# A change to a kernel

A Trainium2 kernel in raw Bass. Each change is traced through the code before it is run; then its result is given, and at the end why.

## The inputs

From the reference program:

~~~python
D_MODEL = 1024
BATCH = 1
SEQ = 256
DEPTH = 2
HEAD_DIM = 64
NSA_HEADS = 8
NSA_GROUPS = 2
CMP_BLOCK = 32
CMP_STRIDE = 16
CMP_HIDDEN = 256
SEL_BLOCK = 64
SEL_TOPK = 8
NSA_WINDOW = 512
SWA_HEADS = 8
SWA_GROUPS = 2
SWA_WINDOW = 128
FOX_HEADS = 8
FOX_GATE_BIAS = 3.0
Q_BLOCK = 128
REL_BUCKETS = 32
REL_MAX_DIST = 128
D_FF = 2816
N_BRANCH = 3
LN_EPS = 1e-5
DN_ALPHA = (2 * DEPTH) ** 0.25
DN_BETA = (8 * DEPTH) ** -0.25
W_A = NSA_HEADS * HEAD_DIM
KV_A = NSA_GROUPS * HEAD_DIM
W_B = SWA_HEADS * HEAD_DIM
KV_B = SWA_GROUPS * HEAD_DIM
W_C = FOX_HEADS * HEAD_DIM
D_IN = W_A + 6 * KV_A + 3 * NSA_HEADS + W_B + 2 * KV_B + 3 * W_C + FOX_HEADS
N_MIXERS = 2
SSD_D_INNER = 2 * D_MODEL
SSD_HEAD_DIM = 64
SSD_N_HEADS = SSD_D_INNER // SSD_HEAD_DIM
SSD_N_GROUPS = 4
SSD_HEADS_PER_GROUP = SSD_N_HEADS // SSD_N_GROUPS
SSD_D_STATE = 128
SSD_D_CONV = 4
SSD_CHUNK = 128
SSD_CONV_DIM = SSD_D_INNER + 2 * SSD_N_GROUPS * SSD_D_STATE
ATT_HEAD_DIM = 64
ROPE_THETA = 500000.0
def setup_inputs(seed=0):
    out = dict(first_inputs(seed))
    for name, value in second_inputs(seed + 1).items():
        if name != "x":
            out[name + "_2"] = value
    return out
def setup_inputs(seed=0):
    import zlib
    import numpy as np
    out = dict(_drawn_inputs(seed))
    spreads = {}
    factors = {'cmp_pe_k': 28.302,
     'cmp_pe_v': 5.167,
     'swa_sinks': 7.675,
     'fox_b_f': 39.64,
     'b_gate': 51.826,
     'ssd_conv_b_2': 3.151,
     'ssd_d_2': 30.103,
     'ssd_norm_w_2': 5.033,
     'moe_b_router_group_2': 18.366,
     'moe_b_router_expert_2': 6.492}
    for name, (base, spread) in spreads.items():
        noise = np.random.default_rng([zlib.crc32(name.encode()), seed]).standard_normal(out[name].shape)
        drawn = base * np.exp(spread * noise) if base else spread * noise
        out[name] = jnp.asarray(drawn.astype(out[name].dtype))
    for name, factor in factors.items():
        out[name] = (out[name] * factor).astype(out[name].dtype)
    return out
~~~

## The kernel

This version passes the check below. Parts that the changes do not touch are left out, as marked.

~~~python
from contextlib import ExitStack
import numpy as np
import concourse.bass as bass
from concourse import mybir
F32 = mybir.dt.float32
F32R = mybir.dt.float32r
I32 = mybir.dt.int32
ALU = mybir.AluOpType
ACT = mybir.ActivationFunctionType
AX = mybir.AxisListType.X
P = 128
D = 1024
S = 256
KT = D // P
TT = S // P
DEPTH = 2
HD = 64
SCALE = HD ** -0.5
NEG = -1e30
D_FF = 2816
CHUNK = 256
EXPERTS = 32
HIDDEN = 512
ALPHA = (2 * DEPTH) ** 0.25
LN_EPS = 1e-5
NC_CMP = 15
RING = 12
SLOT = 2048
AHEAD = RING - 2
# ... lines 30 to 35 stand in the diff
SLOTS = 64
class Signal:
    def __init__(self, sem, credit=0):
        self.sem = sem
        self.base = credit
        self.issued = credit
    def one(self):
        self.issued += 1
        return 1
    def at(self, n):
        return self.base + n
class Chain:
    def __init__(self, sem):
        self.sem = sem
        self.n = 0
    def link(self, eng, ins):
        self.n += 1
        ins.then_inc(self.sem, 1)
        eng.wait_ge(self.sem, self.n)
class WeightStream:
# ... lines 56 to 62 left out
        self.issued = RING
# ... lines 64 to 76 left out
    def issue(self, sp, upto):
        for pos in range(self.issued, min(upto, len(self.loads))):
# ... lines 79 to 81 left out
            for into, src in self.loads[pos]:
                sp.dma_start(into(self.slot(pos)), src).then_inc(self.landed[pos % RING], 16)
        self.issued = max(self.issued, upto)
# ... lines 85 to 118 left out
class Core:
    def __init__(self, nc, ctx, a, out):
# ... lines 121 to 125 left out
        def sb(name, shape):
            return ctx.enter_context(nc.sbuf_tensor(name, shape, F32))
        self.ring = sb("ring", [P, RING, SLOT])
        self.x = sb("x_rows", [P, TT, D])
        self.xT = sb("xT", [P, KT, S])
        self.norm = sb("norm_params", [P, 2, D])
        self.E = sb("bias_tiles", [P, 17 * 384])
        self.ident = sb("ident", [P, P])
        self.ones = sb("ones", [P, P])
# ... lines 135 to 140 stand in the diff
        self.scratch = nc.dram_tensor("bias_scratch", [16, 512], F32, kind="Internal").ap()
        self.slots_dram = nc.dram_tensor("slots_scratch", [DEPTH, EXPERTS, S], F32, kind="Internal").ap()
        self.over = ctx.enter_context(nc.sbuf_tensor("slots_overrun", [1, 1], I32))
        self.lent = 0
        self.open_arena()
        ctx.callback(self.close_arena)
        self.gates_dram = nc.dram_tensor("gates_scratch", [DEPTH, EXPERTS, S], F32, kind="Internal").ap()
        self.small = self.counted("small_loads_landed")
# ... lines 149 to 151 left out
        self.norm_loaded = self.counted("norm_params_landed")
        self.hid_full = self.counted("hidden_products_full")
        self.sg_full = self.counted("silu_full")
# ... lines 155 to 160 stand in the diff
        self.w_split = self.counted("weight_parts_ready")
        self.units_done = self.counted("weight_unit_products_done", credit=UNITS)
        self.h_hi = self.counted("hidden_upper_part_ready")
        self.x_new = self.counted("x_rows_ready")
        self.xT_ps = self.counted("xT_in_psum")
# ... lines 166 to 177 left out
        self.mix = self.counted("mixer_rows_ready")
# ... lines 179 to 187 left out
        self.dve_chain = Chain(ctx.enter_context(nc.semaphore("vector_chain")))
        self.act_chain = Chain(ctx.enter_context(nc.semaphore("scalar_chain")))
        self.dense = [DenseCounts(self, l) for l in range(DEPTH)]
        self.packed = [PackedCounts(self, l) for l in range(DEPTH)]
        landed = [ctx.enter_context(nc.semaphore(f"weights_landed_{n}")) for n in range(RING)]
        used = ctx.enter_context(nc.semaphore("weights_used"))
# ... lines 194 to 200 stand in the diff
        self.lent += 1
    def counted(self, name, credit=0):
        s = Signal(self.ctx.enter_context(self.nc.semaphore(name)), credit)
        self.counts.append(s)
        return s
    def next_stage(self):
        for s in self.counts:
            s.base = s.issued
# ... lines 209 to 215 stand in the diff
        self.etaken += n
        assert self.etaken <= 17 * 384
        return v
def window(view, offset, dims):
    return bass.AP(view.tensor, view.offset + offset, [view.ap[0]] + dims)
def setup_stage(c):
    nc, a, ps = c.nc, c.a, c.ps
    c.taken = 0
# ... lines 224 to 228 left out
    s = c.stream
    with nc.Block() as block:
        @block.sync
# ... lines 232 to 237 stand in the diff
            sp.dma_start(E_v[:, 16, :], a["c_causal"]).then_inc(c.small.sem, 16)
            sp.dma_start(c.tri[:, :, :], a["c_tri"]).then_inc(c.small.sem, 16)
            sp.dma_start(c.tiny[:, 0:2], a["c_cols"]).then_inc(c.small.sem, 16)
            s.issue(sp, RING + AHEAD)
        @block.scalar
        def _(act):
            act.wait_ge(c.setup_dve.sem, 2)
# ... lines 245 to 251 stand in the diff
                    m = pe.transpose(ps[:, 2 * t + k // 4, (k % 4) * P:(k % 4 + 1) * P],
                                     c.x[:, t, k * P:(k + 1) * P], c.ident[:, :])
            m.then_inc(c.setup_pe.sem, 1)
        @block.vector
        def _(dve):
            dve.memset(c.ones[:, :], 1.0)
            dve.memset(c.zeros[:, :], 0.0)
            dve.memset(c.tiny[:, 2:3], 0.0).then_inc(s.used, RING)
            dve.memset(c.tiny[:, 3:4], 0.0).then_inc(c.h_full.sem, 4)
            dve.memset(c.tiny[:, 8:9], 0.0).then_inc(c.units_done.sem, UNITS)
            dve.memset(c.tiny[:, 4:8], 0.0).then_inc(c.setup_dve.sem, 1)
            dve.wait_ge(c.setup_pe.sem, 1)
            dve.tensor_tensor(brow[0:16, :], ps[0:16, 7, :], bmask[0:16, :], ALU.add).then_inc(c.setup_dve.sem, 1)
            dve.wait_ge(c.setup_pe.sem, 2)
            for t in range(TT):
# ... lines 267 to 273 stand in the diff
    def __init__(self, c, chunks, source):
        self.chunks = chunks
        self.source = source
        self.loops = chunks // BODY
        self.tail = chunks % BODY
        self.pad = c.stream.align()
        self.pos = len(c.stream.loads)
        for n in range(3 * chunks):
            c.stream.add(source(n % RING, n // RING))
def issue_mlp(s, sp, mlp):
    p0 = mlp.pos
    s.issue(sp, p0 + RING)
    if mlp.loops > 1:
        with sp.Fori(1, mlp.loops) as i:
            for q in range(RING):
                sp.wait_ge(s.used, i * RING + (p0 + q - RING + 1))
                into, src = mlp.source(q, i)
                sp.dma_start(into(s.slot(q)), src).then_inc(s.landed[q], 16)
    s.issued = max(s.issued, p0 + RING * mlp.loops)
# ... lines 293 to 297 left out
def flip_bias_stage(c):
    c.taken = 0
# ... lines 300 to 302 left out
    with c.nc.Block() as block:
        @block.sync
        def _(sp):
            sp.dma_start(flip, c.a["c_flip"]).then_inc(c.small.sem, 16)
        @block.tensor
        def _(pe):
            pe.wait_ge(c.bias_landed.sem, 16)
            pe.wait_ge(c.small.sem, c.small.at(16))
            for h in range(N_TILES):
                if h >= 8:
                    sig = (c.aux_dve, c.aux_act)[h % 2]
                    pe.wait_ge(sig.sem, sig.at(h // 2 - 3))
                pe.matmul(c.ps[:, h % 8, 0:384], flip, E_v[:, h, :], start=True, stop=True).then_inc(c.aux_pe.sem, c.aux_pe.one())
        @block.vector
        def _(dve):
            for h in range(0, N_TILES, 2):
                dve.wait_ge(c.aux_pe.sem, c.aux_pe.at(h + 1))
                dve.tensor_copy(E_v[:, h, :], c.ps[:, h % 8, 0:384]).then_inc(c.aux_dve.sem, c.aux_dve.one())
        @block.scalar
        def _(act):
            for h in range(1, N_TILES, 2):
                act.wait_ge(c.aux_pe.sem, c.aux_pe.at(h + 1))
                act.activation(E_v[:, h, :], c.ps[:, h % 8, 0:384], ACT.Copy).then_inc(c.aux_act.sem, c.aux_act.one())
    c.small.issued += 16
    c.next_stage()
def mlp_stage(c, mlp, load_norm, load_first=None):
    c.close_arena()
    with ExitStack() as scope:
        def sb(name, shape, dtype=F32R):
            return scope.enter_context(c.nc.sbuf_tensor(f"{name}_{c.lent}", shape, dtype))
        w_parts = [[sb(f"weight_{part}_{b}", [P, UNIT]) for part in ("upper", "lower")] for b in range(UNITS)]
        x_parts = [sb(f"x_{part}", [P, KT, S]) for part in ("upper", "lower")]
        h_parts = [sb(f"hidden_{part}", [P, 2, S]) for part in ("upper", "lower")]
        hid = [sb(f"hidden_{b}", [P, S], F32) for b in range(2)]
        sg = [sb(f"silu_{b}", [P, S], F32) for b in range(2)]
        mlp_programs(c, mlp, load_norm, load_first, w_parts, x_parts, h_parts, hid, sg)
    c.open_arena()
PARTS = ((0, 0), (1, 0), (0, 1))
def mlp_programs(c, mlp, load_norm, load_first, w_parts, x_parts, h_parts, hid, sg):
    nc, ps, s = c.nc, c.ps, c.stream
    p0 = mlp.pos
    slots0 = [s.value[p0 + q] for q in range(RING)]
    TURN = 2 * BODY
    def units(n):
        order = ((0, 0), (1, 0), (0, 1), (1, 1), (2, 0), (2, 1))
# ... lines 348 to 351 left out
    def part(b, which, slot):
        v = w_parts[b][which][:, :]
# ... lines 354 to 361 left out
    with nc.Block() as block:
        @block.sync
        def _(sp):
            if load_first:
                load_first(c, sp)
            issue_mlp(s, sp, mlp)
        @block.tensor
        def _(pe):
# ... lines 370 to 373 left out
            def chunk(i, n):
                for u, (slot, half, b) in enumerate(units(n)):
                    pe.wait_ge(c.w_split.sem, i * 6 * BODY + c.w_split.at(6 * n + u + 1))
                    w = [part(b, which, slot) for which in range(2)]
                    if u < 4:
# ... lines 379 to 381 left out
                        for k in range(KT):
                            for of_w, of_x in PARTS:
                                mm = pe.matmul(ps[:, 4 + m % 4, u % 2 * S:(u % 2 + 1) * S], w[of_w][:, k, :],
                                               x_parts[of_x][:, k, :], start=(k == 0 and (of_w, of_x) == PARTS[0]),
                                               stop=(k == KT - 1 and (of_w, of_x) == PARTS[-1]))
# ... lines 387 to 393 left out
                    mm.then_inc(c.units_done.sem, 1)
            pe.wait_ge(c.x_split.sem, c.x_split.at(4))
# ... lines 396 to 404 stand in the diff
                        act.wait_ge(s.landed[slot], i * 16 + slots0[slot])
                    act.wait_ge(c.units_done.sem, i * 6 * BODY + c.units_done.at(6 * n + u - UNITS + 1))
                    act.activation(part(b, 0, slot), source(slot, half), ACT.Copy).then_inc(c.w_hi.sem, 1)
# ... lines 408 to 411 left out
                    act.activation(sg[m % 2][:, :], ps[:, 4 + m % 4, 0:S], ACT.Silu).then_inc(c.sg_full.sem, 1)
            for part_k in range(4):
# ... lines 414 to 419 stand in the diff
                for u, (slot, half, b) in enumerate(units(n)):
                    dve.wait_ge(c.w_hi.sem, i * 6 * BODY + c.w_hi.at(6 * n + u + 1))
                    dve.tensor_tensor(part(b, 1, slot), source(slot, half), part(b, 0, slot).bitcast(F32),
                                      ALU.subtract).then_inc(c.w_split.sem, 1)
                for j in range(2):
# ... lines 425 to 432 left out
                    dve.tensor_tensor(h_parts[1][:, j, :], hid[m % 2][:, :], h_parts[0][:, j, :].bitcast(F32),
                                      ALU.subtract).then_inc(c.h_full.sem, 1)
            for part_k in range(4):
                k = slice(2 * part_k, 2 * part_k + 2)
                dve.wait_ge(c.x_hi.sem, c.x_hi.at(part_k + 1))
                dve.tensor_tensor(x_parts[1][:, k, :], c.xT[:, k, :], x_parts[0][:, k, :].bitcast(F32),
                                  ALU.subtract).then_inc(c.x_split.sem, 1)
            bodies(dve, chunk)
    for sig in (c.sg_full, c.h_full, c.h_hi):
        sig.issued += 2 * mlp.chunks
    for sig in (c.w_hi, c.w_split, c.units_done):
        sig.issued += 6 * mlp.chunks
    c.x_hi.issued += 4
    c.x_split.issued += 4
    c.next_stage()
def norm_loader(c, gamma, beta):
    def load(act):
        act.dma_start(c.norm[:, 0, :], gamma.partition_broadcast(P)).then_inc(c.norm_loaded.sem, 16)
        act.dma_start(c.norm[:, 1, :], beta.partition_broadcast(P)).then_inc(c.norm_loaded.sem, 16)
# ... lines 452 to 500 stand in the diff
                for t in range(TT):
                    pe.wait_ge(c.x_new.sem, c.x_new.at(t + 1))
# ... lines 503 to 512 stand in the diff
        self.copy = copy
        self.engine = engine
        self.needs = needs
        self.frees = frees
def run_projections(c, groups, pe=None, act=None, dve=None, banks=(4, 5, 6, 7), owed=0):
    s = c.stream
# ... lines 519 to 547 left out
def settle(c, pe, owed):
    if owed:
        pe.drain().then_inc(c.stream.used, owed)
# ... lines 551 to 556 left out
def feature_tiles(c, pos, cols, dst, engine, frees=0):
# ... lines 558 to 561 left out
    def __init__(self, q, k, nk, bias, values, extra=None, sink=None):
# ... lines 563 to 565 left out
        self.bias = bias
# ... lines 567 to 569 left out
def attention_stage(c, units, raw, nm, lsum, before=None):
    nc, ps, s = c.nc, c.ps, c.stream
    n = len(units)
    norm = c.norm[:, :, :].rearrange("p k n -> p (k n)")
# ... lines 574 to 582 left out
    with nc.Block() as block:
        @block.tensor
        def _(pe):
            for step in range(n + 3):
# ... lines 587 to 609 left out
                if 0 <= u < n:
# ... lines 611 to 615 left out
                    for slot, k0, col in blocks(u):
                        last = seen[slot] + 1 == sum(1 for b in blocks(u) if b[0] == slot)
# ... lines 618 to 622 left out
        def _(dve):
            ch = c.dve_chain
            for step in range(n + 4):
                u = step
                if u < n:
# ... lines 628 to 632 left out
                    ins = dve.scalar_tensor_tensor(sv, lay(u, ps[:, u % 2, :]), SCALE, un.bias, ALU.mult, ALU.add)
                    ins.then_inc(c.s_ready.sem, c.s_ready.one())
                    dve.wait_ge(c.s_ready.sem, c.s_ready.at(u + 1))
                    ch.link(dve, dve.tensor_reduce(mx[u % 2], sv, AX, ALU.max))
                    if un.sink is not None:
                        ins = dve.tensor_scalar(nm[:, u, :], mx[u % 2], -1.0, un.sink, ALU.mult, ALU.min)
                    else:
                        ins = dve.tensor_scalar(nm[:, u, :], mx[u % 2], -1.0, None, ALU.mult)
                    ins.then_inc(c.nm_ready.sem, c.nm_ready.one())
# ... lines 642 to 647 left out
        def _(act):
            for step in range(n + 2):
                u = step
                if u < n:
                    act.wait_ge(c.nm_ready.sem, c.nm_ready.at(u + 1))
                    sv = lay(u, sb_s[u % 3])
                    for slot in range(2):
                        ins = act.activation(sv[:, slot, :], sv[:, slot, :], ACT.Exp, bias=nm[:, u, slot:slot + 1],
                                             accum_out=lsum[:, u, slot:slot + 1])
                    ins.then_inc(c.p_ready.sem, c.p_ready.one())
# ... lines 658 to 667 left out
def transpose_mix(c, rows, outT, n):
# ... lines 669 to 677 left out
    def scalar(act):
        for g in range(n // 2):
            act.wait_ge(c.mixT_ps.sem, c.mixT_ps.at(g + 1))
            act.activation(outT[:, 2 * g:2 * g + 2, :], c.ps[:, 4 + g % 4, :].rearrange("p (f n) -> p f n", f=2),
                           ACT.Copy).then_inc(c.mixT.sem, c.mixT.one())
    return tensor, scalar
class MixPlan:
    def __init__(self, c, l):
        s, a = c.stream, c.a
        w = a["w_in"][l]
        def pair(c0, i):
            def part(g, h):
                lo, src = (2 * h + g) * HD, c0 + 256 * g + (2 * i + h) * HD
# ... lines 691 to 718 left out
    c.taken = 0
# ... lines 720 to 743 left out
def mix_projection_stage(c, plan, b, l):
# ... lines 745 to 764 left out
    def value_rows(pos, i):
        w = cols8(s.slot(pos))
        return Group(lambda bank: [[(bank[:, t * S:(t + 1) * S], c.xT[:, k, t * P:(t + 1) * P], w[:, k, :])
                                    for k in range(KT)] for t in range(TT)],
# ... lines 769 to 771 left out
    gf = Group(lambda bank: [[(bank[:, t * 32:(t + 1) * 32], c.xT[:, k, t * P:(t + 1) * P], wgf[:, k, 0:32])
                              for k in range(KT)] for t in range(TT)],
# ... lines 774 to 778 left out
              + [straight_tiles(plan.kc[i], b["kT"][:, 3 + 2 * i:5 + 2 * i, :]) for i in range(2)]
              + [value_rows(plan.vc[i], i) for i in range(2)] + [gf])
    with nc.Block() as block:
# ... lines 782 to 787 stand in the diff
            settle(c, pe, owed)
        @block.scalar
        def _(act):
            for dst, src in ((b["pe"], a["c_pe"][l]), (b["bf"], a["fox_b_f"][l].partition_broadcast(P)),
                             (b["sinks"], a["swa_sinks"][l].partition_broadcast(P)), (b["bgate"], a["c_bgate"][l])):
                act.dma_start(dst, src).then_inc(c.small.sem, 16)
            run_projections(c, groups, act=act)
        @block.vector
        def _(dve):
            run_projections(c, groups, dve=dve)
    c.small.issued += 64
    c.next_stage()
def mix_small_stage(c, plan, b):
    nc, s, ps = c.nc, c.stream, c.ps
    z2, hidT, hrow = b["z2"], b["hidT"], b["hrow"]
    zc = window(b["raw"], 0, [[16 * 2 * NC_CMP, 2], [2 * NC_CMP, 16], [1, 2 * NC_CMP]])
    with nc.Block() as block:
        @block.sync
        def _(sp):
            s.issue(sp, plan.proj_end + AHEAD)
# ... lines 808 to 843 left out
        def _(act):
# ... lines 845 to 847 left out
            act.activation(b["lt"][:, 1, :, :], b["lt"][:, 1, :, :], ACT.Ln, bias=c.ones[:, 0:1]).then_inc(c.aux_act.sem, c.aux_act.one())
            act.wait_ge(c.aux_pe.sem, c.aux_pe.at(1))
            for v in range(2):
                r = slice(64 * v, 64 * v + 2 * NC_CMP)
                ins = act.activation(hrow[r, :], ps[r, 4 + v, 0:CHUNK], ACT.Gelu_apprx_tanh)
            ins.then_inc(c.aux_act.sem, c.aux_act.one())
            act.wait_ge(c.aux_pe.sem, c.aux_pe.at(3))
            act.activation(hidT, ps[:, 4:6, 0:64].rearrange("p v (j n) -> p v j n", j=2)[:, :, :, 0:2 * NC_CMP],
                           ACT.Copy).then_inc(c.aux_act.sem, c.aux_act.one())
# ... lines 857 to 859 left out
        def _(dve):
            ch = c.dve_chain
            dve.wait_ge(c.small.sem, c.small.at(0))
            for v in range(2):
                ins = dve.tensor_tensor(window(b["raw"], v * 16 * 2 * NC_CMP, [[2 * NC_CMP, 16], [NC_CMP, 2], [1, NC_CMP]]),
                                        window(z2, v * 2 * P, [[1, 16], [P, 2], [8, NC_CMP]]),
                                        window(b["pe"], v * 16, [[1, 16], [0, 2], [0, NC_CMP]]), ALU.add)
            ins.then_inc(c.aux_dve.sem, c.aux_dve.one())
            for t in range(TT):
                ins = dve.tensor_tensor(b["lt"][:, 0, t, :], b["gf"][:, t, 24:32], b["bf"], ALU.add)
# ... lines 870 to 882 left out
def mix_units(c, b):
    def bias(h):
# ... lines 885 to 913 left out
def mix_combine_stage(c, b):
    nc = c.nc
    raw, nm, lsum, es, G = b["raw"], b["nm"], b["lsum"], b["es"], b["G"]
    rows = c.arena[:, 0:2 * 1536].rearrange("p (s n) -> p s n", s=2)
    outT_v = raw[:, 0:24, :, :].rearrange("p u s d -> p (u s d)").rearrange("p (f n) -> p f n", f=12)
    tensor, scalar = transpose_mix(c, rows, outT_v, 12)
    with nc.Block() as block:
        @block.vector
        def _(dve):
            ch = c.dve_chain
            dve.tensor_tensor(es, nm[:, 24:32, :], spread(b["sinks"], 2), ALU.subtract).then_inc(c.aux_dve.sem, c.aux_dve.one())
# ... lines 925 to 929 left out
            for br, col in ((0, 1), (1, 2), (2, 0)):
                gv = bass.AP(G.tensor, G.offset + col, [G.ap[0], [3, 8], [24, 2]])
                ins = dve.tensor_tensor(lsum[:, 8 * br:8 * br + 8, :], lsum[:, 8 * br:8 * br + 8, :], gv, ALU.mult)
# ... lines 933 to 943 left out
            dve.tensor_tensor(head_rows(0), head_rows(0), raw[:, 8:16, :, :], ALU.add).then_inc(c.mix.sem, c.mix.one())
        @block.scalar
        def _(act):
            act.wait_ge(c.aux_dve.sem, c.aux_dve.at(1))
            act.activation(es, es, ACT.Exp).then_inc(c.aux_act.sem, c.aux_act.one())
            scalar(act)
        @block.tensor
        def _(pe):
            pe.wait_ge(c.mix.sem, c.mix.at(1))
            tensor(pe)
# ... lines 954 to 956 left out
    nc, s, ps = c.nc, c.stream, c.ps
# ... lines 958 to 962 left out
        def _(sp):
            s.issue(sp, plan.end + AHEAD)
# ... lines 965 to 1001 left out
        def _(act):
            load_norm(act)
            for g in range(24):
                act.wait_ge(c.proj_full.sem, c.proj_full.at(g + 1))
                if g >= 2:
                    act.wait_ge(c.merged.sem, c.merged.at(g - 1))
                act.activation(sgm[g % 2], ps[:, 4 + g % 4, 0:S], ACT.Sigmoid, bias=b["bgate"][:, g:g + 1]
                               ).then_inc(c.gate_act.sem, c.gate_act.one())
        @block.vector
        def _(dve):
            ch = c.dve_chain
            for g in range(24):
                br, f = g // 8, g % 8
                dve.wait_ge(c.gate_act.sem, c.gate_act.at(g + 1))
                out = ps[:, 4 + g % 4, S:2 * S]
                if br == 0:
                    dve.tensor_tensor(mT[:, f, :], out, sgm[g % 2], ALU.mult).then_inc(c.merged.sem, c.merged.one())
                else:
                    tmp = tmps[g % 2]
                    dve.wait_ge(c.merged.sem, c.merged.at(g - 1))
                    ch.link(dve, dve.tensor_tensor(tmp, out, sgm[g % 2], ALU.mult))
                    dve.tensor_tensor(mT[:, f, :], mT[:, f, :], tmp, ALU.add).then_inc(c.merged.sem, c.merged.one())
# ... lines 1024 to 1041 left out
def ssd_mixer(c, plan, load_norm):
    nc, s, ps, a = c.nc, c.stream, c.ps, c.a
    c.taken = 0
# ... lines 1045 to 1059 left out
    rstd = c.take(S)
# ... lines 1061 to 1066 left out
    def z_group(i):
# ... lines 1068 to 1070 left out
        return Group(lambda bank: [[(bank[:, j * S:(j + 1) * S], w[:, k, j * P:(j + 1) * P], c.xT[:, k, :])
                                    for k in range(KT)] for j in range(2)], copy, "act", (plan.z[i],), 1)
    with nc.Block() as block:
        @block.sync
        def _(sp):
            for dst, src in ((cols[:, 0:152], a["c_ssd"]), (dtb, a["ssd_dt_bias_2"][0].partition_broadcast(P)),
# ... lines 1077 to 1082 stand in the diff
            for g in range(8 + 24):
                is_z = g < 8
                bank = 4 + g % 4
# ... lines 1086 to 1123 left out
        def _(act):
            for g in range(8):
                act.wait_ge(c.proj_full.sem, c.proj_full.at(g + 1))
                act.activation(zT[:, 2 * g:2 * g + 2, :], ps[:, 4 + g % 4, :].rearrange("p (j n) -> p j n", j=2),
                               ACT.Silu).then_inc(c.by_act.sem, c.by_act.one())
            for i in range(24):
                act.wait_ge(c.by_dve.sem, c.by_dve.at(i + 1))
                act.activation(xbc[:, i, :], conv[i % 2], ACT.Silu).then_inc(c.aux_act.sem, c.aux_act.one())
        @block.vector
        def _(dve):
            ch = c.dve_chain
            dve.wait_ge(c.small.sem, c.small.at(48))
            for i in range(24):
# ... lines 1137 to 1141 left out
                for k in (2, 1, 0):
                    d = 3 - k
                    ins = dve.scalar_tensor_tensor(y[:, d:S], u[:, 0:S - d], conv_w[:, i, k:k + 1], y[:, d:S], ALU.mult, ALU.add)
                    if k:
                        ch.link(dve, ins)
                ins.then_inc(c.by_dve.sem, c.by_dve.one())
# ... lines 1148 to 1152 left out
    with nc.Block() as block:
        @block.scalar
        def _(act):
            ch = c.act_chain
            act.wait_ge(c.aux_dve.sem, c.aux_dve.at(1))
            ch.link(act, act.activation(dt1, dt1, ACT.Exp, scale=-1.0))
            act.activation(alog, alog, ACT.Exp).then_inc(c.aux_act.sem, c.aux_act.one())
            act.activation(dt1, dt1, ACT.Ln, bias=c.ones[:, 0:1]).then_inc(c.aux_act.sem, c.aux_act.one())
# ... lines 1161 to 1204 left out
    with nc.Block() as block:
# ... lines 1206 to 1224 left out
        def _(dve):
            ch = c.dve_chain
            for step in range(NH + 3):
# ... lines 1228 to 1240 left out
                if h >= 0 and h % 2 == 1:
                    i = h // 2
                    dve.wait_ge(c.o_ps.sem, c.o_ps.at(h + 1))
                    ins = dve.scalar_tensor_tensor(xbc[:, i, :], xbc[:, i, :], dskip[:, i:i + 1], ps[:, 2 + i % 2, 0:S], ALU.mult, ALU.add)
                    ins.then_inc(c.o_raw.sem, c.o_raw.one())
# ... lines 1246 to 1248 left out
        def _(act):
            for h in range(NH):
                act.wait_ge(c.s_ready.sem, c.s_ready.at(h + 1))
                if h >= 2:
                    act.wait_ge(c.p_ready.sem, c.p_ready.at(h - 1))
                act.activation(dec[h % 2], diff[h % 2], ACT.Exp).then_inc(c.pt_ready.sem, c.pt_ready.one())
    c.next_stage()
    with nc.Block() as block:
        @block.sync
        def _(sp):
            s.issue(sp, plan.end + AHEAD)
        @block.scalar
        def _(act):
            load_norm(act)
            for i in range(16):
                act.activation(xbc[:, i, :], zT[:, i, :], ACT.Square).then_inc(c.aux_act.sem, c.aux_act.one())
            for g in range(PG):
                act.wait_ge(c.stat.sem, c.stat.at(g + 1))
                act.activation(diff[0][:, 0:S], diff[1][:, 0:S], ACT.Sqrt).then_inc(c.std.sem, c.std.one())
        @block.tensor
        def _(pe):
# ... lines 1270 to 1274 left out
            for r in range(8):
                pe.wait_ge(c.mix.sem, c.mix.at(r // 2 + 1))
# ... lines 1277 to 1286 left out
        def _(dve):
            ch = c.dve_chain
            for g in range(PG):
                dve.wait_ge(c.aux_pe.sem, c.aux_pe.at(g + 1))
                if g:
                    dve.wait_ge(c.std.sem, c.std.at(g))
                dve.tensor_scalar(diff[1][:, 0:S], ps[:, 4 + g, 0:S], 1.0 / 512, 1e-5, ALU.mult, ALU.add).then_inc(c.stat.sem, c.stat.one())
                dve.wait_ge(c.std.sem, c.std.at(g + 1))
                ch.link(dve, dve.reciprocal(rstd, diff[0][:, 0:S]))
                for i in range(4):
                    k = 4 * g + i
                    ins = dve.scalar_tensor_tensor(zT[:, k, :], zT[:, k, :], norm_w[:, k:k + 1], rstd, ALU.mult, ALU.mult)
                ins.then_inc(c.mix.sem, c.mix.one())
# ... lines 1300 to 1314 left out
def router_stage(c, plan, l):
    nc, s, ps, a = c.nc, c.stream, c.ps, c.a
    c.taken = EXPERTS * S
# ... lines 1318 to 1324 left out
    bias = c.take(36)
# ... lines 1326 to 1332 left out
    gT = c.take(S)
    def over(v, t_step, n):
        return bass.AP(v.tensor, v.offset, [v.ap[0], [t_step, 2], [0, n]])
    with nc.Block() as block:
        @block.sync
        def _(sp):
            sp.dma_start(bias[:, 0:4], a["moe_b_router_group_2"][l].partition_broadcast(P)).then_inc(c.small.sem, 16)
            sp.dma_start(bias[:, 4:36], a["moe_b_router_expert_2"][l].partition_broadcast(P)).then_inc(c.small.sem, 16)
            sp.dma_start(first, a["c_first"]).then_inc(c.small.sem, 16)
            sp.dma_start(iota, a["c_iota"]).then_inc(c.small.sem, 16)
            s.issue(sp, plan.router_end + AHEAD)
            sp.wait_ge(c.aux_dve.sem, c.aux_dve.at(7))
# ... lines 1345 to 1350 stand in the diff
            w = cols8(s.slot(plan.router))
            for t in range(TT):
                for k in range(KT):
                    m = pe.matmul(ps[:, 4, t * 64:t * 64 + 36], c.xT[:, k, t * P:(t + 1) * P], w[:, k, 0:36],
                                  start=(k == 0), stop=(k == KT - 1))
# ... lines 1356 to 1369 left out
        def _(act):
            act.wait_ge(c.aux_dve.sem, c.aux_dve.at(1))
            act.activation(eg, eg, ACT.Exp).then_inc(c.aux_act.sem, c.aux_act.one())
            act.wait_ge(c.aux_dve.sem, c.aux_dve.at(3))
            act.activation(sc[:, 5, :], sc[:, 5, :], ACT.Exp).then_inc(c.aux_act.sem, c.aux_act.one())
        @block.vector
        def _(dve):
# ... lines 1377 to 1385 left out
            dve.wait_ge(c.small.sem, c.small.at(64))
# ... lines 1387 to 1391 left out
            dve.tensor_tensor(eg, lg[:, :, 0:4], over(sc[:, 0, :], 1, 4), ALU.subtract).then_inc(c.aux_dve.sem, c.aux_dve.one())
            do(dve.tensor_scalar(og, og, 1.0, -NEG, ALU.subtract, ALU.mult))
            for t in range(TT):
                ins = dve.tensor_tensor(e32[:, t, :].rearrange("p (g n) -> p g n", g=4), lg[:, t, 4:36].rearrange("p (g n) -> p g n", g=4),
# ... lines 1396 to 1404 left out
            dve.tensor_tensor(sc[:, 5, :], sc[:, 0, :], sc[:, 3, :], ALU.subtract).then_inc(c.aux_dve.sem, c.aux_dve.one())
# ... lines 1406 to 1425 left out
    c.taken = kept
    return slots, iota
def experts_stage(c, mlp, l, load_norm, slots, iota):
    nc, ps, s = c.nc, c.ps, c.stream
# ... lines 1430 to 1445 left out
    c.taken = start
# ... lines 1447 to 1466 left out
    with nc.Block() as block:
        @block.sync
        def _(sp):
            issue_mlp(s, sp, mlp)
# ... lines 1471 to 1573 left out
        def _(act):
            load_norm(act)
            def spread_loads(parts, sem):
                for dst, src in parts:
                    act.dma_start(dst, src).then_inc(sem, 16)
            def packed():
# ... lines 1580 to 1584 left out
                def tokens_out(count):
                    act.wait_ge(K.gathered, count)
                    act.activation(xe, ps[:, 4:6, :].rearrange("p b (k n) -> p (b k) n", k=4), ACT.Copy).then_inc(K.xe_full, 1)
                tokens_out(1)
                with act.Fori(0, TURNS) as i:
# ... lines 1590 to 1593 left out
                    act.activation(hT, ps[:, 6, :].rearrange("p (j n) -> p j n", j=4), ACT.Copy).then_inc(K.hT_full, 1)
                    tokens_out(i + 2)
                    act.wait_ge(s.used, i * RING + (p0 + RING))
                    act.activation(y[:, 512:D], ps[:, 6, :], ACT.Copy).then_inc(K.y_full[1], 1)
# ... lines 1598 to 1655 left out
def dilated_mixer(c, plan, load_norm):
    nc, s, ps, a = c.nc, c.stream, c.ps, c.a
    c.taken = 0
# ... lines 1659 to 1684 left out
    def v_group(g, i):
        pos = plan.qkv[g * 6 + 4 + i]
        w = cols8(s.slot(pos))
        return Group(lambda bank: [[(bank[:, t * S:(t + 1) * S], c.xT[:, k, t * P:(t + 1) * P], w[:, k, :])
                                    for k in range(KT)] for t in range(TT)],
# ... lines 1690 to 1694 left out
    with nc.Block() as block:
        @block.sync
        def _(sp):
# ... lines 1698 to 1703 stand in the diff
            settle(c, pe, owed)
        @block.scalar
        def _(act):
            run_projections(c, groups, act=act)
            act.wait_ge(c.aux_dve.sem, c.aux_dve.at(2))
            act.activation(sinT, sinT, ACT.Sin)
            act.activation(cosT, cosT, ACT.Sin)
        @block.vector
        def _(dve):
            ch = c.dve_chain
            dve.wait_ge(c.small.sem, c.small.at(48))
            ch.link(dve, dve.tensor_copy(ang, pos_i))
            ch.link(dve, dve.tensor_scalar(ang, ang, c.tiny[:, 1:2], None, ALU.mult))
            for out, shift in ((sinT, 0.0), (cosT, 0.25)):
                ch.link(dve, dve.tensor_scalar(turns, ang, 1.0 / TWO_PI, shift, ALU.mult, ALU.add))
                ch.link(dve, dve.tensor_scalar(turns, turns, MAGIC, None, ALU.add))
                ch.link(dve, dve.tensor_scalar(turns, turns, MAGIC, None, ALU.subtract))
                ch.link(dve, dve.scalar_tensor_tensor(red, turns, -C1, ang, ALU.mult, ALU.add))
                ch.link(dve, dve.scalar_tensor_tensor(red, turns, -C2, red, ALU.mult, ALU.add))
                ch.link(dve, dve.scalar_tensor_tensor(red, turns, -C3, red, ALU.mult, ALU.add))
                ch.link(dve, dve.tensor_scalar(red, red, shift * TWO_PI, 3.1415925, ALU.add, ALU.min))
                dve.tensor_scalar(out, red, -3.1415925, None, ALU.max).then_inc(c.aux_dve.sem, c.aux_dve.one())
    c.small.issued += 48
    c.next_stage()
    with nc.Block() as block:
        @block.tensor
        def _(pe):
            for i in range(24):
                if i >= 4:
                    pe.wait_ge(c.by_dve.sem, c.by_dve.at(i - 3))
                pe.matmul(ps[:, 4 + i % 4, 0:S], rotm, qk[:, i, :], start=True, stop=True).then_inc(c.aux_pe.sem, c.aux_pe.one())
        @block.vector
        def _(dve):
            ch = c.dve_chain
            for i in range(24):
                dve.wait_ge(c.aux_pe.sem, c.aux_pe.at(i + 1))
                ins = dve.tensor_tensor(rot[:, (i % 2) * S:(i % 2 + 1) * S], ps[:, 4 + i % 4, 0:S], sinT, ALU.mult)
                ins.then_inc(c.by_dve.sem, c.by_dve.one())
                ch.link(dve, dve.tensor_tensor(qk[:, i, :], qk[:, i, :], cosT, ALU.mult))
                dve.tensor_tensor(qk[:, i, :], qk[:, i, :], rot[:, (i % 2) * S:(i % 2 + 1) * S], ALU.add)
# ... lines 1744 to 1751 left out
    c.taken = base_taken
    attention_stage(c, units, raw, nm, lsum)
    c.taken = base_taken
# ... lines 1755 to 1757 left out
    rows = c.take(1024).rearrange("p (s n) -> p s n", s=2)
# ... lines 1759 to 1762 left out
    with nc.Block() as block:
        @block.sync
        def _(sp):
            s.issue(sp, plan.end + AHEAD)
        @block.vector
        def _(dve):
# ... lines 1769 to 1773 left out
            for g in range(3):
                ins = dve.tensor_tensor(w[:, g, :], top, nmv[:, g, :], ALU.subtract)
            ins.then_inc(c.aux_dve.sem, c.aux_dve.one())
# ... lines 1777 to 1781 left out
            for g in range(3):
                ins = dve.tensor_tensor(w[:, g, :], w[:, g, :], den, ALU.mult)
            do(ins)
            hr = rows.rearrange("p s (h d) -> p h s d", h=8)
            for g in range(3):
                rg = raw[:, 8 * g:8 * g + 8, :, :]
                ins = dve.tensor_tensor(hr if g == 0 else rg, rg, spread(w[:, g, :].rearrange("p (u s) -> p u s", s=2), HD), ALU.mult)
            do(ins)
            do(dve.tensor_tensor(raw[:, 8:16, :, :], raw[:, 8:16, :, :], raw[:, 16:24, :, :], ALU.add))
            dve.tensor_tensor(hr, hr, raw[:, 8:16, :, :], ALU.add).then_inc(c.mix.sem, c.mix.one())
        @block.scalar
        def _(act):
            load_norm(act)
            act.wait_ge(c.aux_dve.sem, c.aux_dve.at(1))
            act.activation(w, w, ACT.Exp).then_inc(c.aux_act.sem, c.aux_act.one())
            scalar(act)
        @block.tensor
        def _(pe):
            pe.wait_ge(c.mix.sem, c.mix.at(1))
# ... lines 1801 to 1830 left out
        for l, (ffn1, mix, ffn2) in enumerate(plans):
# ... lines 1832 to 1862 left out
        norm_stage(c, 1.0, last=True)
# ... lines 1864 to 1869 left out
def constants():
# ... lines 1871 to 1894 left out
    p = np.arange(P) % 64
    k["c_cols"] = np.stack([(np.arange(P) >= 31).astype(f), np.where(p < 16, inv[p % 8], 0).astype(f)], 1)
    k["c_iota"] = np.concatenate([np.tile(np.arange(SLOTS, dtype=f), (P, 1)), (np.arange(P) % SLOTS)[:, None].astype(f)], 1)
    first = np.concatenate([8 - np.arange(4), 64 - np.arange(32)]).astype(f)
    k["c_first"] = np.tile(first, (P, 1))
# ... lines 1900 to 1905 left out
           "moe_w_up_2", "moe_w_down_2"]
def lay_out(inputs):
# ... lines 1908 to 1913 stand in the diff
    nw = np.asarray(inputs["ssd_norm_w_2"])[0].reshape(16, P).T
    dsk = np.repeat(np.asarray(inputs["ssd_d_2"])[0], HD).reshape(16, P).T
    arrays["c_ssd"] = np.ascontiguousarray(np.concatenate([cw, cbias, nw, dsk], 1))
    arrays.update(constants())
    return arrays
def kernel(**inputs):
# ... lines 1920 to 1922 left out
    arrays = lay_out(inputs)
    a = {n: nc.dram_tensor(f"in_{n}", v.shape, mybir.dt.from_np(v.dtype), kind="ExternalInput").ap() for n, v in arrays.items()}
# ... lines 1925 to 1928 left out
~~~

## The check

Each version is built for the chip and then run in the instruction-level simulator with its race detector on. The run must end, and the outputs must be finite and agree with the reference within bounds. A version can fail by a data race, a semaphore race, a deadlock, NaN or inf, wrong values, a read of memory that it has not written, or a refusal by the build. The simulator fills memory that was never written with NaN and refuses most reads of bytes that still belong to an earlier tile.

## Change 1, to the kernel above

~~~diff
--- before.py
+++ after.py
@@ -30,6 +30,8 @@
 BODY = 4
 UNITS = 4
 UNIT = SLOT // 2
+ARENA = 14440
+NORMS = 10
 SSD_T = 16
 XBC_T = 24
 N_UNITS = 40
@@ -135,6 +137,8 @@
         self.zeros = sb("zeros", [P, 512])
         self.tri = sb("tri", [P, TT, S])
         self.tiny = sb("tiny", [P, 64])
+        self.normT = sb("norm_params_transposed", [P, NORMS * 2 * KT])
+        self.norms_done = 0
         self.taken = 0
         self.etaken = 0
         self.ps = ctx.enter_context(nc.psum_tensor("ps", [P, 8, 512], F32))
@@ -155,6 +159,9 @@
         self.h_full = self.counted("hidden_full", credit=4)
         self.stat = self.counted("variance_ready")
         self.std = self.counted("std_ready")
+        self.rstd = self.counted("norm_scales_ready")
+        self.rows = self.counted("rows_scaled")
+        self.rows_pending = 0
         self.x_hi = self.counted("x_upper_parts_ready")
         self.x_split = self.counted("x_parts_ready")
         self.w_hi = self.counted("weight_upper_part_ready")
@@ -194,7 +201,7 @@
         self.stream = WeightStream(self.ring, landed, used)
     def open_arena(self):
         self.arena_scope = ExitStack()
-        self.arena = self.arena_scope.enter_context(self.nc.sbuf_tensor(f"arena_{self.lent}", [P, 14600], F32))
+        self.arena = self.arena_scope.enter_context(self.nc.sbuf_tensor(f"arena_{self.lent}", [P, ARENA], F32))
         self.taken = 0
     def close_arena(self):
         self.arena_scope.close()
@@ -209,7 +216,7 @@
     def take(self, n):
         v = self.arena[:, self.taken:self.taken + n]
         self.taken += n
-        assert self.taken <= 14600, self.taken
+        assert self.taken <= ARENA, self.taken
         return v
     def etake(self, n):
         v = self.E[:, self.etaken:self.etaken + n]
@@ -232,6 +239,7 @@
         def _(sp):
             sp.dma_start(c.x[:, :, :], a["x"][0].rearrange("(t p) n -> p t n", p=P)).then_inc(c.small.sem, 16)
             sp.dma_start(c.ident[:, :], a["c_ident"]).then_inc(c.small.sem, 16)
+            sp.dma_start(c.normT[:, :], a["c_norms"]).then_inc(c.small.sem, 16)
             sp.dma_start(rb[0:32, :], a["rel_bias"]).then_inc(c.small.sem, 16)
             sp.dma_start(onehot[0:32, :], a["c_onehot"]).then_inc(c.small.sem, 16)
             sp.dma_start(bmask[0:16, :], a["c_bmask"]).then_inc(c.small.sem, 16)
@@ -245,7 +253,7 @@
             act.dma_start(c.scratch, brow[0:16, :]).then_inc(c.stored.sem, 16)
         @block.tensor
         def _(pe):
-            pe.wait_ge(c.small.sem, 16 * 8)
+            pe.wait_ge(c.small.sem, 16 * 9)
             pe.matmul(ps[0:16, 7, :], rb[0:32, :], onehot[0:32, :], start=True, stop=True).then_inc(c.setup_pe.sem, 1)
             for t in range(TT):
                 for k in range(KT):
@@ -267,7 +275,7 @@
                 m = dve.tensor_copy(c.xT[:, :, t * P:(t + 1) * P],
                                     ps[:, 2 * t:2 * t + 2, :].rearrange("p b (k n) -> p (b k) n", k=4))
             m.then_inc(c.setup_dve.sem, 1)
-    c.small.issued += 128
+    c.small.issued += 144
     c.stored.issued += 16
     c.next_stage()
 class Mlp:
@@ -396,9 +404,11 @@
             bodies(pe, chunk)
             for b in range(4):
                 pe.matmul(ps[:, b, 0:1], c.zeros[0:1, 0:P], c.zeros[0:1, 0:1], start=False, stop=True)
+        @block.gpsimd
+        def _(pool):
+            finish_rows(c, pool)
         @block.scalar
         def _(act):
-            load_norm(act)
             def chunk(i, n):
                 for u, (slot, half, b) in enumerate(units(n)):
                     if half == 0:
@@ -414,6 +424,7 @@
                 k = slice(2 * part_k, 2 * part_k + 2)
                 act.activation(x_parts[0][:, k, :], c.xT[:, k, :], ACT.Copy).then_inc(c.x_hi.sem, 1)
             bodies(act, chunk)
+            load_norm(act)
         @block.vector
         def _(dve):
             def chunk(i, n):
@@ -452,49 +463,73 @@
         c.norm_loaded.issued += 32
     return load
 def norm_stage(c, weight, last=False):
-    nc, ps, s = c.nc, c.ps, c.stream
+    nc, ps = c.nc, c.ps
     c.taken = 0
     stats = c.take(2 * 2 * 6).rearrange("p (t h n) -> p t h n", t=2, h=2)
     mv = c.take(4).rearrange("p (t n) -> p t n", t=2)
-    rstd = c.take(4).rearrange("p (t n) -> p t n", t=2)
+    st = c.take(8).rearrange("p (t n) -> p t n", t=2)
+    gT = c.normT[:, c.norms_done * 2 * KT:(c.norms_done + 1) * 2 * KT]
+    c.norms_done += 1
+    def out_of_psum(t, k):
+        return c.xT[:, k, t * P:(t + 1) * P], ps[:, 4 + 2 * t + k // 4, (k % 4) * P:(k % 4 + 1) * P]
     with nc.Block() as block:
         @block.sync
         def _(sp):
             if last:
                 for t in range(TT):
-                    sp.wait_ge(c.x_new.sem, c.x_new.at(t + 1))
+                    sp.wait_ge(c.mix.sem, c.mix.at(t + 1))
                     sp.dma_start(c.out[0, t * P:(t + 1) * P, :], c.x[:, t, :]).then_inc(c.stored.sem, 16)
                 sp.wait_ge(c.stored.sem, c.stored.at(32))
         @block.vector
         def _(dve):
             ch = c.dve_chain
-            for t in range(TT):
+            def sums(t):
                 ch.link(dve, dve.scalar_tensor_tensor(c.x[:, t, :], c.x[:, t, :], ALPHA / weight,
                                                       ps[:, 2 * t:2 * t + 2, :].rearrange("p b n -> p (b n)"),
                                                       ALU.mult, ALU.add))
+            def variance(t):
                 for half in range(2):
                     ins = dve.bn_stats(stats[:, t, half, :], c.x[:, t, half * 512:(half + 1) * 512])
                 ch.link(dve, ins)
                 ch.link(dve, dve.bn_aggr(mv[:, t, :], stats[:, t, :, :].rearrange("p h n -> p (h n)")))
-                dve.tensor_scalar(rstd[:, t, 0:1], mv[:, t, 1:2], LN_EPS / weight ** 2, None, ALU.add).then_inc(c.stat.sem, c.stat.one())
+                dve.tensor_scalar(st[:, t, 0:1], mv[:, t, 1:2], LN_EPS / weight ** 2, None, ALU.add).then_inc(c.stat.sem, c.stat.one())
+            def scales(t):
+                dve.wait_ge(c.std.sem, c.std.at(t + 1))
+                ch.link(dve, dve.reciprocal(st[:, t, 2:3], st[:, t, 1:2]))
+                dve.scalar_tensor_tensor(st[:, t, 3:4], mv[:, t, 0:1], -1.0, st[:, t, 2:3], ALU.mult, ALU.mult
+                                         ).then_inc(c.rstd.sem, c.rstd.one())
+            sums(0)
+            variance(0)
+            sums(1)
+            scales(0)
+            variance(1)
+            scales(1)
             for t in range(TT):
-                dve.wait_ge(c.std.sem, c.std.at(t + 1))
-                ch.link(dve, dve.reciprocal(rstd[:, t, 0:1], rstd[:, t, 1:2]))
-                ch.link(dve, dve.tensor_scalar(c.x[:, t, :], c.x[:, t, :], mv[:, t, 0:1], rstd[:, t, 0:1], ALU.subtract, ALU.mult))
-                if t == 0:
-                    dve.wait_ge(c.norm_loaded.sem, c.norm_loaded.at(0))
-                ch.link(dve, dve.tensor_tensor(c.x[:, t, :], c.x[:, t, :], c.norm[:, 0, :], ALU.mult))
-                dve.tensor_tensor(c.x[:, t, :], c.x[:, t, :], c.norm[:, 1, :], ALU.add).then_inc(c.x_new.sem, c.x_new.one())
+                if last:
+                    dve.wait_ge(c.x_new.sem, c.x_new.at(t + 1))
+                    if t == 0:
+                        dve.wait_ge(c.norm_loaded.sem, c.norm_loaded.at(0))
+                    ch.link(dve, dve.tensor_tensor(c.x[:, t, :], c.x[:, t, :], c.norm[:, 0, :], ALU.mult))
+                    dve.tensor_tensor(c.x[:, t, :], c.x[:, t, :], c.norm[:, 1, :], ALU.add).then_inc(c.mix.sem, c.mix.one())
+                else:
+                    dve.wait_ge(c.xT_ps.sem, c.xT_ps.at(2 * t + 1))
+                    for k in range(4):
+                        dst, src = out_of_psum(t, k)
+                        dve.tensor_scalar(dst, src, gT[:, k:k + 1], gT[:, KT + k:KT + k + 1], ALU.mult, ALU.add)
         @block.scalar
         def _(act):
             for t in range(TT):
                 act.wait_ge(c.stat.sem, c.stat.at(t + 1))
-                act.activation(rstd[:, t, 1:2], rstd[:, t, 0:1], ACT.Sqrt).then_inc(c.std.sem, c.std.one())
+                act.activation(st[:, t, 1:2], st[:, t, 0:1], ACT.Sqrt).then_inc(c.std.sem, c.std.one())
+                act.wait_ge(c.rstd.sem, c.rstd.at(t + 1))
+                act.activation(c.x[:, t, :], c.x[:, t, :], ACT.Identity, scale=st[:, t, 2:3], bias=st[:, t, 3:4]
+                               ).then_inc(c.x_new.sem, c.x_new.one())
             if not last:
                 for t in range(TT):
-                    act.wait_ge(c.xT_ps.sem, c.xT_ps.at(t + 1))
-                    act.activation(c.xT[:, :, t * P:(t + 1) * P],
-                                   ps[:, 4 + 2 * t:6 + 2 * t, :].rearrange("p b (k n) -> p (b k) n", k=4), ACT.Copy)
+                    act.wait_ge(c.xT_ps.sem, c.xT_ps.at(2 * t + 2))
+                    for k in range(4, KT):
+                        dst, src = out_of_psum(t, k)
+                        act.activation(dst, src, ACT.Identity, scale=gT[:, k:k + 1], bias=gT[:, KT + k:KT + k + 1])
         @block.tensor
         def _(pe):
             if not last:
@@ -503,10 +538,22 @@
                     for k in range(KT):
                         m = pe.transpose(ps[:, 4 + 2 * t + k // 4, (k % 4) * P:(k % 4 + 1) * P],
                                          c.x[:, t, k * P:(k + 1) * P], c.ident[:, :])
-                    m.then_inc(c.xT_ps.sem, c.xT_ps.one())
+                        if k % 4 == 3:
+                            m.then_inc(c.xT_ps.sem, c.xT_ps.one())
     if last:
         c.stored.issued += 32
     c.next_stage()
+    c.rows_pending = c.norm_loaded.issued
+def finish_rows(c, pool):
+    if c.rows_pending:
+        pool.wait_ge(c.norm_loaded.sem, c.rows_pending)
+        for which, op in ((0, ALU.mult), (1, ALU.add)):
+            for t in range(TT):
+                ins = pool.tensor_tensor(c.x[:, t, :], c.x[:, t, :], c.norm[:, which, :], op)
+            ins.then_inc(c.rows.sem, c.rows.one())
+            if which == 0:
+                pool.wait_ge(c.rows.sem, c.rows.at(1))
+    c.rows_pending = 0
 class Group:
     def __init__(self, products, copy, engine, needs=(), frees=0):
         self.products = products
@@ -782,6 +829,9 @@
         @block.sync
         def _(sp):
             s.issue(sp, plan.cw1[0][0] + AHEAD)
+        @block.gpsimd
+        def _(pool):
+            finish_rows(c, pool)
         @block.tensor
         def _(pe):
             _, owed = run_projections(c, groups, pe=pe)
@@ -1077,6 +1127,9 @@
                              (alog, a["ssd_a_log_2"][0].partition_broadcast(P))):
                 sp.dma_start(dst, src).then_inc(c.small.sem, 16)
             s.issue(sp, plan.proj_end + AHEAD)
+        @block.gpsimd
+        def _(pool):
+            finish_rows(c, pool)
         @block.tensor
         def _(pe):
             owed = 0
@@ -1345,6 +1398,9 @@
             sp.dma_start(c.gates_dram[l], gT[0:32, :]).then_inc(c.stored.sem, 16)
             sp.dma_start(c.slots_dram[l], sT[0:32, :]).then_inc(c.stored.sem, 16)
             sp.wait_ge(c.stored.sem, c.stored.at(32))
+        @block.gpsimd
+        def _(pool):
+            finish_rows(c, pool)
         @block.tensor
         def _(pe):
             s.ready(pe, plan.router)
@@ -1698,6 +1754,9 @@
             for dst, src in ((masks, a["c_dilated"]), (rotm, a["c_rot"]), (pos_i, a["positions_2"][0].partition_broadcast(P))):
                 sp.dma_start(dst, src).then_inc(c.small.sem, 16)
             s.issue(sp, plan.proj_end + AHEAD)
+        @block.gpsimd
+        def _(pool):
+            finish_rows(c, pool)
         @block.tensor
         def _(pe):
             _, owed = run_projections(c, groups, pe=pe)
@@ -1908,6 +1967,9 @@
     arrays = {n: np.ascontiguousarray(inputs[n]) for n in _DIRECT}
     pe = [np.asarray(inputs[n]).reshape(DEPTH, 16, P).transpose(0, 2, 1) for n in ("cmp_pe_k", "cmp_pe_v")]
     arrays["c_pe"] = np.ascontiguousarray(np.concatenate(pe, 2))
+    rows = [inputs[n + p][l] for l in range(DEPTH) for n in ("ln1", "ln2", "ln3") for p in ("_g", "_b")]
+    rows += [inputs["ln_" + p + "_2"][i, j] for i in range(DEPTH) for j in range(2) for p in ("g", "b")]
+    arrays["c_norms"] = np.ascontiguousarray(np.stack([np.asarray(r) for r in rows]).reshape(2 * NORMS * KT, P).T)
     arrays["c_bgate"] = np.ascontiguousarray(np.asarray(inputs["b_gate"]).reshape(DEPTH, 24, P).transpose(0, 2, 1))
     cw = np.asarray(inputs["ssd_conv_w_2"])[0].reshape(4, 24, P).transpose(2, 1, 0).reshape(P, 96)
     cbias = np.asarray(inputs["ssd_conv_b_2"])[0].reshape(24, P).T
~~~

### Trace

1. Hunks in order.
- ARENA = 14440 and NORMS = 10 are added.
- A new SBUF tensor `normT` [128, 160] and a counter `norms_done` appear.
- New signals `rstd` and `rows`, plus the host integer `rows_pending`.
- The arena shrinks from 14600 to 14440 columns, and so does the assert.
- Setup gains one DMA into `normT`. The PE wait becomes 16 * 9 and `small.issued` 144.
- `mlp_programs` gains a gpsimd program, and `load_norm(act)` moves from the head to the tail of the scalar program.
- `norm_stage` is reordered. ACT scales `c.x`, DVE and ACT apply gamma and beta on the way from PSUM banks 4-7 to `xT`, and `xT_ps` counts twice per t.
- `finish_rows` on gpsimd applies `c.norm` to `c.x`. It is placed in the mlp, mix projection, ssd, router and dilated blocks.
- `lay_out` builds `c_norms`.

2. Does the space fit? Bytes per partition: ring 98304; x, xT and norm 24576; E 26112; ident and ones 1024; zeros 2048; tri 2048; tiny 256; normT 640; arena 57760; overrun 4. The sum is 212772, against about 208 KiB. The old sum had 58400 for the arena and no normT, which is also 212772. The mlp scope takes 32768 + 16384 + 4096 + 2048 + 2048 = 57344, which fits in the 57760 freed. Whether every stage's `take` stays within 14440 depends on lines left out.

3. Setup count. The sync DMAs are x, ident, normT, rb, onehot, bmask, causal, tri and cols, nine in all. 9 * 16 = 144 matches both the wait and the issued total. `normT` is first read in the first norm stage, after this wait.

4. Layout of `c_norms`. Twenty rows of 1024 reshape to (160, 128) and transpose, so column = row * 8 + k. Norm m has gamma at 16m + k and beta at 16m + 8 + k. `gT[:, k]` and `gT[:, KT + k]` with base 16m agree. Rows list ln1, ln2, ln3 per layer and then four of the second model, ten norms. The calls that fix this order are partly left out.

5. Norm stage on DVE. `sums(0)` is linked; `variance(0)` links bn_stats and bn_aggr and then increments `stat`. ACT waits stat at 1, writes st[0,1], increments std. `scales(0)` waits std at 1, links the reciprocal into st[0,2], and the product st[0,3] increments `rstd`. ACT waits rstd at 1 and then reads both columns. Could ACT overwrite x rows that DVE still reads? bn_stats of t=0 is linked before `stat`, and `sums(1)` touches only t=1. For t=1 the same chain holds. This is ordered.

6. PE and PSUM. After x_new at 1, PE writes bank 4 (k 0-3), xT_ps 1, then bank 5, xT_ps 2. For t=1 it writes banks 6 and 7, counts 3 and 4. DVE waits 2t+1 = 1, 3 and reads banks 4, 6. ACT waits 2t+2 = 2, 4 and reads banks 5, 7. No bank has two engines at once. DVE writes xT k 0-3 and ACT k 4-7, which are disjoint. Each operand is legal: one PSUM input, and [P, 1] scalars from SBUF.

7. The last norm. DVE waits x_new at t+1 and norm_loaded at its base, links the multiply, and its add increments `mix`. Sync waits `mix` at t+1 and stores. This order is complete.

8. `finish_rows` internally. Gpsimd multiplies t=0 and t=1 (the second increments rows to base+1), waits for base+1, then adds. Could the t=0 add read a stale product? The Trainium skill's GPSIMD page says that each core serves its own 16 partitions and that cores are not ordered among each other. Both passes use the same partitions on the same core, and the wait on the later multiply stands between them. All operands are SBUF.

9. Who else touches `c.norm` while gpsimd reads it? In the mix projection, ssd, router and dilated blocks, the printed scalar programs call no `load_norm`; the loads come in later blocks. The attention scratch alias of `c.norm` is also a later block.

10. The mlp block differs. For the first mlp `rows_pending` is 0, so gpsimd does nothing. The mlp after the mix norm of layer 0 has `rows_pending` above 0. Gpsimd waits for that count, then reads `c.norm[:, 0, :]` and `c.norm[:, 1, :]`. In the same block, ACT ends with `bodies(act, chunk)` and `load_norm(act)`, which issues two DMAs into `c.norm[:, 0, :]` and `c.norm[:, 1, :]`.

11. Does any wait put the DMAs after gpsimd? `load` as printed holds two dma_start lines and no wait. ACT's printed waits are on `s.landed` and `c.units_done`; its others guard hidden and silu data, in lines left out. Gpsimd increments only `c.rows`, and the only printed waiter on it is gpsimd itself. PE and DVE print no wait on `c.rows` that could carry the order across. The move to the tail makes the overlap unlikely in time, since four [128, 1024] operations are short beside the mlp, but it adds no edge. The read of the old gamma and beta and the write of the new ones are unordered.

12. The semaphore. The norm stage no longer waits norm_loaded when `last` is false, so gpsimd's wait is the only one on the old loads. The new DMAs increment the same semaphore with no order against that wait, so a second, semaphore-side fault exists at the same place. The data write begins before its completion increment arrives.

13. Weighing. Arithmetic, layout, PSUM banks and space hold where printed. The unordered pair on `c.norm` in every mlp that follows a norm stage is present on every schedule, and a detector that goes by ordering edges would report it at the layer 0 second mlp. A detector that needs actual overlap would let it through. The forecast is a data race, with the semaphore race on `norm_loaded` second.

Verdict before the run: it fails with a data race (chance of passing: 17 in 100).

### Result

The version failed with a data race.

~~~text
RaceCondition: Single-core race (core 0)
WRITE(norm_params) without proper synchronization with prior op READ(norm_params) which is Pool instruction #11, but this WRITE is only synchronized with Pool instructions through #9. The current op is SDMA packets on HWDGE queue of Activation (qActDynamicHW) engines 0,1,2,3,4,5,6,7,8,9,10,11,12,13,14,15 (#9 on engine 0).
Prior Instruction I-5473 :  PL TensorTensor out=[dt.float32@x_rows_set+1024:[[2048, 128], [1, 1024]]] in=[dt.float32@x_rows_set+1024:[[2048, 128], [1, 1024]], dt.float32@norm_params_set:[[2048, 128], [1, 1024]]] op=AluOpType.mult  update:S[rows_scaled]++1
Current Instruction I-5719 : ACT DMACopy out=[dt.float32@norm_params_set:[[2048, 128], [1, 1024]]] in=[dt.float32@in_ln3_g_set:[[0, 128], [1, 1024]]] queue=qActDynamicHW mode=Copy oob_is_err=True cce_op=AluOpType.bypass single_packet=False ant_dge_precooked=True  update:S[norm_params_landed]+=16
~~~

## Trying a fix

Steps 10 and 11 found this: Pool #11, the `rows_scaled` multiply I-5473, reads `norm_params`; the ACT copy I-5719 of `in_ln3_g_set` overwrites it, ordered only through Pool #9. ACT must await both `finish_rows` passes before `load_norm(act)`, which also orders step 12's increments after Pool's wait.

~~~diff
--- before.py
+++ after.py
@@ -352,4 +352,5 @@
     slots0 = [s.value[p0 + q] for q in range(RING)]
     TURN = 2 * BODY
+    unfinished = c.rows_pending
     def units(n):
         order = ((0, 0), (1, 0), (0, 1), (1, 1), (2, 0), (2, 1))
@@ -425,4 +426,6 @@
                 act.activation(x_parts[0][:, k, :], c.xT[:, k, :], ACT.Copy).then_inc(c.x_hi.sem, 1)
             bodies(act, chunk)
+            if unfinished:
+                act.wait_ge(c.rows.sem, c.rows.at(2))
             load_norm(act)
         @block.vector
~~~

`finish_rows` increments `rows` once after its multiplies and once after its adds, so `at(2)` covers every read of both norm rows and comes after Pool's wait on `norm_loaded`. `unfinished` is saved before `finish_rows` clears `rows_pending`, and is 0 in the first mlp, so no wait lacks its increments. Pool waits only on loads issued earlier and on itself, so no cycle arises. No space is added. A hidden fault in later stages or in the norm order remains possible, but a pass is likelier. Chance of passing: 83 in 100.

The patched version passed the check.

The run confirms that the wait at the tail of the mlp removes the reported race and that no other check fails; the patched version was not run on a chip. The patch cures the fault: both passes of `finish_rows` end before the reload. It gives up the overlap of the norm loads with those passes and keeps every line of the change. The other blocks that call `finish_rows` print no `load_norm`, so none shows another place to mend.

## Why change 1 failed

Two accesses to the same bytes from different engines, at least one of them a write, need a semaphore path between them, also when one side is a DMA; the rule comes from the message and from the Trainium skill's architecture page. In the original kernel the DVE read `c.norm` inside `norm_stage`'s own block, and in the mlp `load_norm` ran in a later block. The change moved the read into the block that loads.

On a chip nothing orders the pair, so the old gamma or beta could be overwritten while in use. The loads are issued after the whole mlp, so a loss is unlikely. Not run; unclear.

The trace in hindsight. Steps 10 and 11 decided it and hold. Step 13's place, the layer 0 second mlp, fits `in_ln3_g` in the message, and the result settles its doubt: the detector goes by ordering edges. Recounted: 212772 bytes against about 208 KiB, 57344 in 57760, nine setup DMAs for 144, and `normT` columns 16m and 16m + 8. Step 12's semaphore fault was not reported; in the patched version the wait on `c.rows` puts the new loads after gpsimd's wait, so it is gone there. Steps 2, 4 and 11 rested partly on left-out lines; the patched version's result supports the space and layout in the simulator.

To carry over. When a read is deferred into a later block on another engine, list every write to that buffer from the read's old place to the end of the new block, DMA reloads included. Each write that must follow the read needs an ordering path from the reader's completion, directly or through other engines, since late placement in a program is not an ordering.
